# A change to a kernel

A Trainium2 kernel in Tile. Each change is traced through the code before it is run; then its result is given, and at the end why.

## The inputs

From the reference program:

~~~python
D_MODEL = 1024
BATCH = 1
SEQ = 256
DEPTH = 2
GRID_W = 64
CTX_LEN = 256
CHUNK = 128
Q_BLOCK = 128
EPS = 1e-6
ROPE_BASE = 10000.0
ML_HEADS = 4
ML_DQK = D_MODEL // (2 * ML_HEADS)
ML_DV = D_MODEL // (2 * ML_HEADS)
RET_HEADS = 4
RET_DQK = D_MODEL // (2 * RET_HEADS)
RET_DV = D_MODEL // (2 * RET_HEADS)
DA_HEADS = 8
DA_DHEAD = D_MODEL // (2 * DA_HEADS)
DA_DV = 2 * DA_DHEAD
N_GROUPS = 4
EXPERTS_PER_GROUP = 8
N_EXPERTS = N_GROUPS * EXPERTS_PER_GROUP
TOP_K = 2
D_EXPERT = D_MODEL // 2
MOE_BLOCK = 256
N_EVEN = (DEPTH + 1) // 2
N_ODD = DEPTH // 2
EVEN_SPLITS = (ML_HEADS * ML_DQK, ML_HEADS * ML_DQK, ML_HEADS * ML_DV, ML_HEADS * ML_DV,
               2 * ML_HEADS, 2 * ML_HEADS,
               RET_HEADS * RET_DQK, RET_HEADS * RET_DQK, RET_HEADS * RET_DV, RET_HEADS * RET_DV)
EVEN_IN = sum(EVEN_SPLITS)
EVEN_SPLIT_IDX = tuple(int(s) for s in np.cumsum(EVEN_SPLITS)[:-1])
EVEN_MIX_W = ML_HEADS * ML_DV + RET_HEADS * RET_DV
F32 = jnp.float32
~~~

The reference program's inputs, by name, type and shape:

~~~text
x: float32 [1, 256, 1024]
c: float32 [1, 1024]
ctx: float32 [1, 256, 1024]
c_ctx: float32 [1024]
w_mod: float32 [2, 1024, 6144]
b_mod: float32 [2, 6144]
norm1_g: float32 [2, 1024]
norm2_g: float32 [2, 1024]
w_in_even: float32 [1, 1024, 4112]
ml_gate_b: float32 [1, 2, 2, 4]
ml_norm_g: float32 [1, 4, 128]
ret_log_decay: float32 [1, 2, 4]
ret_norm_g: float32 [1, 4, 128]
w_out_even: float32 [1, 1024, 1024]
w_in_odd: float32 [1, 1024, 3072]
da_lambda: float32 [1, 4, 64]
da_norm_g: float32 [1, 8, 128]
w_out_odd: float32 [1, 1024, 1024]
router_g_w: float32 [2, 1024, 4]
router_g_b: float32 [2, 4]
router_e_w: float32 [2, 1024, 32]
router_e_b: float32 [2, 32]
w1: float32 [2, 32, 1024, 512]
w3: float32 [2, 32, 1024, 512]
w2: float32 [2, 32, 512, 1024]
final_norm_g: float32 [1024]
~~~

## The kernel

This version passes the check below. Parts that the changes do not touch are left out, as marked.

~~~python
import itertools
import math
from contextlib import ExitStack
import numpy as np
import concourse.bass as bass
import concourse.tile as tile
from concourse import mybir
from concourse._compat import with_exitstack
F32 = mybir.dt.float32
F32R = mybir.dt.float32r
BF16 = mybir.dt.bfloat16
I32 = mybir.dt.int32
# ... lines 13 to 19 left out
CAP = 64
NEXP = 32
LAM_INIT = 0.8 - 0.6 * math.exp(-0.3)
def _tables():
# ... lines 24 to 28 left out
    cols["iota"] = np.broadcast_to(np.arange(1, CAP + 1, dtype=f), (128, CAP))
# ... lines 30 to 55 left out
    off, at = {}, 0
# ... lines 57 to 63 left out
def tile_backbone(ctx, tc, x, c, ctx_in, c_ctx, w_mod, b_mod, norm1_g, norm2_g, w_in_even, ml_gate_b,
# ... lines 65 to 72 left out
        if DBG is not None and name in DBG:
            nc.sync.dma_start(DBG[name], ap)
    def open_pool(name, bufs=1, side="left", space=None):
# ... lines 76 to 79 left out
    slots, once = [0, 0, 0], []
    keep = open_pool("keep")
# ... lines 82 to 261 left out
        for half in range(2):
# ... lines 263 to 287 left out
        for half in range(2):
# ... lines 289 to 350 left out
        nt = t1 - t0
# ... lines 352 to 372 left out
    class Router:
# ... lines 374 to 510 left out
        def finish(self, rk, idle):
            nt, selb, eg, e = self.nt, self.selb, self.eg, self.e
            for i in range(nt):
                for q in range(i):
                    mm(rk[:, i, :], lhsT=ones_b.to_broadcast([128, 128]), rhs=selb[:, q, :], start=(q == 0), stop=False)
                mm(rk[:, i, :], lhsT=stri_b, rhs=selb[:, i, :], start=(i == 0), stop=True)
            for i in range(nt):
                mm(rk[:, nt, :], lhsT=ones_b.to_broadcast([128, 128]), rhs=selb[:, i, :], start=(i == 0), stop=(i == nt - 1))
            gst, post, got = gs[:, 0:nt], pos[:, 0:nt], go[:, 0:nt]
            V.scalar_tensor_tensor(post, rk[:, 0:nt, :], 1.0, selb[:, 0:nt], op0=ALU.add, op1=ALU.mult)
            for i in range(nt):
                busy(idle, pos[:, i, :], 208)
            def st(name):
                return keep.tile([128, nt], F32, tag=f"r_{name}", name=name)
            def gates():
                V.tensor_scalar(ovf, rk[:, nt, :], CAP + 0.5, None, op0=ALU.is_ge)
                g1, g2 = st("g1"), st("g2")
                V.tensor_reduce(g1, eg, axis=AX.X, op=ALU.add)
                V.scalar_tensor_tensor(g1, e, 1.0, g1, op0=ALU.add, op1=ALU.mult)
                V.reciprocal(g1, g1)
                V.tensor_tensor(g2, e, g1, op=ALU.mult)
                V.tensor_tensor(gst, gst, g1.unsqueeze(2).to_broadcast([128, nt, 32]), op=ALU.mult)
                for i in range(nt):
                    V.scalar_tensor_tensor(gst[:, i], self.sec[:, i], g2[:, i:i + 1], gst[:, i], op0=ALU.mult, op1=ALU.add)
                V.scalar_tensor_tensor(got, post, CAP + 0.5, gst, op0=ALU.is_ge, op1=ALU.mult)
            self.gates = gates
    def row(vec, q, hl, pool, pp, name):
        r = pool.tile([128, D], F32, tag=name, name=name)
        for half, ps in bcast_row(vec, q, hl, pp, "ps"):
            S.activation(r[:, 512 * half:512 * half + 512], ps, AF.Copy)
        return r
    def moe(l, tiles, rt, ahead):
        nt = len(tiles)
        nT = 128 * nt
        nq = 2 if nt == 4 else 1
        vh, vl = rt.vh, rt.vl
        pool = open_pool(f"moe{l}")
        pp = open_pool(f"moeps{l}", space=PSUM)
        w1v = w1[l].rearrange("e (p k) f -> e p k f", k=8)
        w3v = w3[l].rearrange("e (p k) f -> e p k f", k=8)
        w2v = w2[l].rearrange("e (p k) d -> e p k d", k=4)
        sel, xgs, NTMP = {}, {}, 3
        mpool = [open_pool(f"moea{l}")]
        def space(tag, pool=pool):
            return pool.tile([128, 2048], F32R, tag=tag, name="w0")
        at = state["slot"] % len(slots)
        slots[:] = slots[at:] + slots[:at]
        state["slot"] = 0
        slots.append(lambda: space("ws"))
        once[:] = slots
        del once[[n for n, at in enumerate(once) if at == 0][-1]]
        once.insert(7, lambda: space("xg1"))
        extra = [lambda: space("m", mpool[0]), lambda: space("yhl")]
        once.insert(9, extra.pop(l))
        once.insert(11, extra.pop())
        def prep(eg):
            es = slice(4 * eg, 4 * eg + 4)
            sel[eg] = pool.tile([128, nt, 4, CAP], F32R, tag="Pm", bufs=1, name="Pm")
            xgs[eg] = pool.tile([128, 8, 4 * CAP], F32, tag=f"xg{eg % 2}", bufs=1, name="xg")
            return V.tensor_tensor(sel[eg], iota.unsqueeze(1).unsqueeze(1).to_broadcast([128, nt, 4, CAP]),
                                   pos[:, 0:nt, es].unsqueeze(3).to_broadcast([128, nt, 4, CAP]), op=ALU.is_equal)
        def bank(shape, name):
            return pp.tile(shape, F32, tag="x", bufs=4, name=name)
        def gather(eg, kk):
            Pm, xg = sel[eg], xgs[eg]
            pg = bank([128, 2, 4 * CAP], "ga")
            for r in range(2):
                k = 2 * kk + r
                for i in range(nt):
                    rhs = Pm[:, i].rearrange("p e s -> p (e s)")
                    if eg == 0 and i >= nt - 2:
                        mm(pg[:, r, :], lhsT=rt.v[:, i - nt + 2, k, :], rhs=rhs.bitcast(F32), start=(i == 0), stop=(i == nt - 1))
                        continue
                    mm(pg[:, r, :], lhsT=vh[i][:, k, :], rhs=rhs, start=(i == 0), stop=False)
                    mm(pg[:, r, :], lhsT=vl[i][:, k, :], rhs=rhs, start=False, stop=(i == nt - 1))
            S.activation(xg[:, 2 * kk:2 * kk + 2, :], pg, AF.Copy)
        def gated(p):
            Pg = pool.tile([128, nt, 2, CAP], F32, tag="Pg", name="Pg")
            for i in range(nt):
                for q in range(2):
                    e = 2 * p + q
                    V.tensor_scalar(Pg[:, i, q, :], iota, pos[:, i, e:e + 1], gs[:, i, e:e + 1], op0=ALU.is_equal, op1=ALU.mult)
            return Pg
        def spread(Pg):
            gtp = bank([128, nt, 128], "gg")
            for i in range(nt):
                T.transpose(gtp[:, i, :], Pg[:, i].rearrange("p e s -> p (e s)"), ident)
            Gm = pool.tile([128, nt, 128], F32R, tag="Gm", name="Gm")
            S.activation(Gm, gtp, AF.Sign)
            gsl = pool.tile([128, 1], F32, tag="gsl", name="gsl")
            V.tensor_reduce(gsl, gtp.rearrange("p a b -> p (a b)"), axis=AX.X, op=ALU.add)
            return Gm, gsl
        def scatter(Gm, yhl, half, final=False):
            yh, yl = yhl[:, 0, half], yhl[:, 1, half]
            hs = slice(512 * half, 512 * half + 512)
            for i, j in enumerate(tiles):
                sc = bank([128, 512], "sc")
                mm(sc, lhsT=Gm[:, i, :], rhs=yh, start=True, stop=False)
                mm(sc, lhsT=Gm[:, i, :], rhs=yl, start=False, stop=True)
                if nq == 1:
                    V.tensor_tensor(h[j][:, hs], sc, h[j][:, hs], op=ALU.add)
                    yield
                    continue
                tmp = mpool[0].tile([128, 512], F32, tag="tmp", bufs=NTMP, name="tmp")
                V.tensor_tensor(tmp, sc, m5s[0][:, 1 if j < 2 else 0, hs], op=ALU.mult)
                (V if final and half else G).tensor_tensor(h[j][:, hs], h[j][:, hs], tmp, op=ALU.add)
                if final:
                    square(half, j)
                yield
        def square(half, j):
            junk = pool.tile([128, 512], F32, tag="g", bufs=1, name="junk")
            S.activation(junk, h[j][:, 512 * half:512 * half + 512], AF.Square, accum_out=ssq[:, half, j:j + 1])
        m5s = []
        def start():
            mpool.pop().release()
            mpool.append(open_pool(f"moeb{l}"))
            hl = split_rows(mpool[0], msb2, ("tmp", "tmp"), NTMP)
            m5 = mpool[0].tile([128, nq, D], F32, name="m5")
            m5s.append(m5)
            for q in range(nq):
                for half in range(2):
                    ps = bank([128, 512], "bcps")
                    mm(ps, lhsT=sel2[:, 2 + half, q:q + 1].to_broadcast([128, 128]), rhs=hl, start=True, stop=True)
                    S.activation(m5[:, q, 512 * half:512 * half + 512], ps, AF.Copy)
        srcs = []
        late = 2 if nq == 1 else 0
        for e in range(0, NEXP + late, 2):
            if e < NEXP:
                for q in range(2):
                    for half in range(2):
                        srcs += [(w[e + q, :, 4 * half:4 * half + 4, :], (4, 512)) for w in (w1v, w3v)]
            if late <= e < NEXP:
                for kk in range(2):
                    srcs += [(w2v[e + q - late, :, 2 * kk:2 * kk + 2, :], (2, 1024)) for q in range(2)]
        for half in range(late):
            for kk in range(2):
                srcs.append((w2v[NEXP - 2:NEXP, :, 2 * kk:2 * kk + 2, 512 * half:512 * half + 512].rearrange("e p k d -> p e k d"),
                             (2, 2, 512)))
        loaded = []
        def fetch(n):
            for _ in range(min(n, len(srcs))):
                loaded.append(wslot(*srcs.pop(0)))
        def take():
            if not loaded:
                fetch(1)
            return loaded.pop(0)
        def count_overflow():
            novf = pool.tile([128, 1], F32, tag="novf", bufs=1, name="novf")
            V.tensor_reduce(novf, ovf, axis=AX.X, op=ALU.add)
            novi = pool.tile([128, 1], I32, tag="novi", bufs=1, name="novi")
            V.tensor_copy(novi, novf)
            return nc.values_load(novi[0:1, 0:1], min_val=0, max_val=nT * 2 // (CAP + 1))
        def overflow(n_ov):
            ob = pool.tile([128, nt, 128], F32, tag="Pm", bufs=1, name="ob")[:, :, 0:32]
            km = pool.tile([128, 1], F32, tag="okm", bufs=1, name="okm")
            oh = pool.tile([128, 32], F32, tag="Pg", name="ooh")
            eid = pool.tile([128, 1], I32, tag="oid", bufs=1, name="oid")
            gcol = pool.tile([128, nt], F32, tag="ogc", bufs=1, name="ogc")
            def oslot(src):
                v = mpool[0].tile([128, 512], F32, tag="tmp", bufs=NTMP, name="ow")
                nc.sync.dma_start(v, src)
                return v
            with tc.For_i(0, n_ov, 1):
                V.tensor_tensor(oh, ovf, cost, op=ALU.mult)
                V.tensor_reduce(km, oh, axis=AX.X, op=ALU.max)
                V.tensor_scalar(oh, oh, km, None, op0=ALU.is_equal)
                V.tensor_tensor(ovf, ovf, oh, op=ALU.subtract)
                V.tensor_scalar(km, km, -1.0, float(NEXP), op0=ALU.mult, op1=ALU.add)
                V.tensor_copy(eid, km)
                V.tensor_tensor(ob, go[:, 0:nt, :], oh.unsqueeze(1).to_broadcast([128, nt, 32]), op=ALU.mult)
                V.tensor_reduce(gcol, ob, axis=AX.X, op=ALU.add)
                ev = nc.values_load(eid[0:1, 0:1], engines=(mybir.EngineType.SP,), min_val=0, max_val=NEXP - 1)
                for i, j in enumerate(tiles):
# ... lines 684 to 690 left out
                            T.transpose(pt[:, kk, :], vs[:, 4 * half + kk, :], ident)
                        S.activation(xt[:, 4 * half:4 * half + 4, :], pt, AF.Copy)
                    pa = pp.tile([128, 512], F32, tag="f1", bufs=2, name="opa")
                    pb = pp.tile([128, 512], F32, tag="f1", bufs=2, name="opb")
                    for k in range(8):
                        for wv, ps in ((w1v, pa), (w3v, pb)):
                            w = oslot(wv[bass.ds(ev, 1), :, k, :].squeeze(0))
                            mm(ps, lhsT=xt[:, k, :], rhs=w, start=(k == 0), stop=(k == 7))
                    gg = mpool[0].tile([128, 512], F32, tag="tmp", bufs=NTMP, name="og")
                    S.activation(gg, pa, AF.Silu)
                    V.tensor_tensor(gg, gg, pb, op=ALU.mult)
                    gps = bank([128, 4, 128], "ogt")
                    gv = gg.rearrange("s (p k) -> s k p", k=4)
                    for k in range(4):
                        T.transpose(gps[:, k, :], gv[:, k, :], ident)
                    gT = pool.tile([128, 8, 256], F32, tag="xg1", name="ogT").rearrange("p a b -> p (a b)")[:, 0:512].rearrange("p (a b) -> p a b", a=4)
                    S.activation(gT, gps, AF.Copy)
                    y = [pp.tile([128, 512], F32, tag="y", bufs=2, name="oy") for _ in range(2)]
                    for k in range(4):
                        for half in range(2):
                            w = oslot(w2v[bass.ds(ev, 1), :, k, 512 * half:512 * half + 512].squeeze(0))
                            mm(y[half], lhsT=gT[:, k, :], rhs=w, start=(k == 0), stop=(k == 3))
                    for half in range(2):
                        hs = slice(512 * half, 512 * half + 512)
                        tmp = mpool[0].tile([128, 512], F32, tag="tmp", bufs=NTMP, name="otmp")
                        V.scalar_tensor_tensor(tmp, y[half], gcol[:, i:i + 1], m5s[0][:, cq, hs], op0=ALU.mult, op1=ALU.mult)
                        V.tensor_tensor(h[j][:, hs], h[j][:, hs], tmp, op=ALU.add)
        def pe_order():
            order = tc.manual_schedule(engines={mybir.EngineType.PE})
            order.__enter__()
            return order
        def up(p, q, gg):
            xg = xgs[p // 2]
            o1, o3 = (64, 0) if q == 0 else (0, 64)
            f1 = pp.tile([128, 512], F32, tag="f1", bufs=2, name="f1")
            xsl = slice((2 * (p % 2) + q) * CAP, (2 * (p % 2) + q + 1) * CAP)
            for half in range(2):
                if p == 0 and q == 0 and half:
                    for kk in (2, 3):
                        gather(0, kk)
                    with tc.issue_after(chosen.ins):
                        for i in range(nt - 2, nt):
                            rt.low(i, rt.v[:, i - nt + 2])
                wa, wb = take(), take()
                for kk in range(4):
                    k = 4 * half + kk
                    mm(f1[o1:o1 + 64, :], lhsT=xg[:, k, xsl], rhs=wa[:, kk, :], start=(k == 0), stop=(k == 7),
                       tile_position=(0, o1))
                    mm(f1[o3:o3 + 64, :], lhsT=xg[:, k, xsl], rhs=wb[:, kk, :], start=(k == 0), stop=(k == 7),
                       tile_position=(0, o3))
            S.activation(gg[o3:o3 + 64, :], f1[o1:o1 + 64, :], AF.Silu)
            V.tensor_tensor(gg[o3:o3 + 64, :], gg[o3:o3 + 64, :], f1[o3:o3 + 64, :], op=ALU.mult)
        def turn_hidden(gg, tag):
            gps = bank([128, 4, 128], "gt")
            gv = gg.rearrange("s (p k) -> s k p", k=4)
            for k in range(4):
                T.transpose(gps[:, k, :], gv[:, k, :], ident)
            if tag == "g":
                gT = pool.tile([128, 512], F32, tag="g", name="gT")
            else:
                gT = pool.tile([128, 2048], F32R, tag=tag, name="gT").bitcast(F32)[:, 0:512]
            gT = gT.rearrange("p (a b) -> p a b", a=4)
            S.activation(gT, gps, AF.Copy)
            return gT
        def y_banks():
            return [pp.tile([128, 512], F32, tag="y", bufs=2, name="y") for _ in range(2)]
        def down(gT, y):
            for kk in range(2):
                ws = [take(), take()]
                for half in range(2):
                    for r in range(2):
                        k = 2 * kk + r
                        for q in range(2):
                            mm(y[half][64 * q:64 * q + 64, :], lhsT=gT[:, k, 64 * q:64 * q + 64],
                               rhs=ws[q][:, r, 512 * half:512 * half + 512], start=(k == 0), stop=(k == 3),
                               tile_position=(0, 64 * q))
        def down_part(gT, y, half, kk):
            w = take()
            for r in range(2):
                k = 2 * kk + r
# ... lines 771 to 778 stand in the diff
                S.activation(yh, y[half], AF.Copy, scale=gsl)
                V.scalar_tensor_tensor(yl, y[half], gsl, yh.bitcast(F32), op0=ALU.mult, op1=ALU.subtract)
                return
            t = mpool[0].tile([128, 512], F32, tag="tmp", bufs=NTMP, name="tmp")
            V.scalar_tensor_tensor(t, y[half], gsl, m5s[0][:, 0, 512 * half:512 * half + 512], op0=ALU.mult, op1=ALU.mult)
            S.activation(yh, t, AF.Copy)
            V.tensor_tensor(yl, t, yh.bitcast(F32), op=ALU.subtract)
        order = pe_order()
        fetch(12)
        rt.finish(pp.tile([128, nt + 1, 32], F32, tag="f1", bufs=2, name="rank"), bank([128, 512], "idle"))
        chosen = prep(0)
        with tc.issue_after(chosen.ins):
            rt.gates()
        for kk in range(2):
            gather(0, kk)
        npair = NEXP // 2
        ng = npair // 2
        def run(items):
            for _ in items:
                pass
        def some(n):
            for _ in range(n):
                next(pend, None)
        def rest():
            idle = bank([128, 512], "idle")
            for _ in range(4):
                busy(idle, ident[:, 0:32], 352)
        if nq == 2:
            pend = iter(())
            for p in range(npair):
                eg, pi = p // 2, p % 2
                Pg = gated(p)
                gg = pool.tile([128, 512], F32, tag="g", bufs=1, name="g")
                more = eg < ng - 1
                if pi == 0 and more:
                    prep(eg + 1)
                if p == 1:
                    n_ov = count_overflow()
                for q in range(2):
                    up(p, q, gg)
                if p == 1:
                    start()
                some(nt // 2)
                if more:
                    gather(eg + 1, 2 * pi)
                some(nt - 1)
                gT = turn_hidden(gg, "g")
                some(1)
                if more:
                    gather(eg + 1, 2 * pi + 1)
                run(pend)
                Gm, gsl = spread(Pg)
                y = y_banks()
                down(gT, y)
                if p == npair - 1:
                    rest()
                    ahead()
                yhl = split_y()
                for half in range(2):
                    scaled(y, yhl, gsl, half)
                pend = itertools.chain(*[scatter(Gm, yhl, half, p == npair - 1) for half in range(2)])
        else:
            gg = Pg = None
            for p in range(npair):
                eg, pi = p // 2, p % 2
                more = eg < ng - 1
                before, gates = gg, Pg
                gg = pool.tile([128, 512], F32, tag="g", bufs=1, name="g")
                if pi == 0 and more:
                    prep(eg + 1)
                if p == 1:
                    n_ov = count_overflow()
                up(p, 0, gg)
                if p:
                    gT = turn_hidden(before, "yhl")
                up(p, 1, gg)
                if p == 1:
                    start()
                if p:
                    Gm, gsl = spread(gates)
                    y = y_banks()
                    down(gT, y)
                    yhl = split_y()
                    for half in range(2):
                        scaled(y, yhl, gsl, half)
                Pg = gated(p)
                if more:
                    gather(eg + 1, 2 * pi)
# ... lines 867 to 884 stand in the diff
        order = pe_order()
        if nq == 1:
            for j in tiles:
                square(0, j)
            run(scatter(Gm, yhl, 1))
            for j in tiles:
                square(1, j)
        else:
            run(pend)
            idle = bank([128, 512], "idle")
            for j in tiles[0:2]:
                busy(idle, h[j][:, 992:1024], 320)
        order.__exit__(None, None, None)
        pp.release()
        mpool.pop().release()
        pool.release()
    def out_proj(W, z, acc, acctag, out, ready=None, filler=None, kept=None, keeps=None):
        banks = [acc.tile([128, 512], F32, tag=acctag, name="oacc") for _ in z]
        for k in range(8):
            while ready is not None and not ready(k):
                yield (next(filler) if filler else 0.0) or 0.5
            hi, lo = kept[k] if kept else W.take()
            if keeps is not None:
                keeps.append((hi, lo))
            for d, (t0, ah, al) in zip(banks, z):
                sl = slice(t0, t0 + 128)
                mm(d, lhsT=ah[:, k, sl], rhs=hi, start=(k == 0), stop=False)
                mm(d, lhsT=ah[:, k, sl], rhs=lo, start=False, stop=False)
                mm(d, lhsT=al[:, k, sl], rhs=hi, start=False, stop=(k == 7))
            if k < 7:
                yield 0.7 * len(banks)
        for at, d in zip(out, banks):
            at.append(d)
        yield 0.7 * len(banks)
    dk_scale = 128.0 ** -0.5
    NS, NC0, NE0, NC1 = 10, 5, 2, 4
    wsp = open_pool("wsplit")
    rowp = open_pool("rows0")
    accp = open_pool("acc0", bufs=4, space=PSUM)
    pp = open_pool("ps0", bufs=3, space=PSUM)
    mpp = open_pool("mp0", bufs=1, space=PSUM)
    pool = open_pool("p0", side="right")
    modp = open_pool("modp", side="right")
    def s2k(name):
        return pool.tile([128, 512], F32, tag="s2k", bufs=NS, name=name)
    sh0 = modp.tile([128, 2, 8], F32, name="sh0")
    a10 = modp.tile([128, 2, 8], F32, name="a10")
    def t8(tag, name):
        return pool.tile([128, 4, 512], F32, tag="q8" + tag, name=name)
    sel4 = modp.tile([128, 4], F32, name="sel4")
    idv = ident.rearrange("p (v s q) -> p v s q", v=2, s=2)
    V.tensor_tensor(sel4.rearrange("p (v q) -> p v q", v=2), idv[:, :, 0, 0:2], idv[:, :, 1, 0:2], op=ALU.add)
    junk = [t8("a", "nt_a").rearrange("p (j a) b -> p j (a b)", j=2)[:, j, :] for j in range(2)]
    src = norm_tokens(modp, junk, modp.tile([128, 4, 128], F32, name="dg"), pp, "ps")
    we = w_in_even[0]
    W = Weights(wsp, by_columns(we, (0, 512, 1024, 1536, 2064, 2576, 3088, 3600)))
    def space0(kk):
        return pool.tile([128, 4, 512], F32, tag=("q8e", "q8f", "AT", "q8b", "q8c", "q8d")[kk % 6], name="wm")
    wq = [mod_load(0, space0)]
    prow = modp.tile([128, 2, 512], F32, tag="gm", bufs=2, name="prow")[0:48, 0, 0:128]
    nc.sync.dma_start(prow[0:16, :], norm1_g.rearrange("l (k p) -> (l k) p", p=128))
    nc.sync.dma_start(prow[16:20, :], ml_norm_g[0])
    nc.sync.dma_start(prow[20:24, :], ret_norm_g[0])
    nc.sync.dma_start(prow[24:32, :], da_norm_g[0])
    nc.sync.dma_start(prow[32:48, :], b_mod[0, 0:2 * D].rearrange("(k p) -> k p", p=128))
    W.load(1)
    wq += [mod_load(1, space0), mod_load(2, space0)]
    W.load(1)
    uh, ul = split_tokens()
    def norm_columns():
        pt = pp.tile([128, 48], F32, tag="ps", name="pct")
        T.transpose(pt, prow, ident[0:48, 0:48])
        V.tensor_copy(pcol, pt)
        V.tensor_scalar(pcol[:, 40:48], pcol[:, 40:48], 1.0, None, op0=ALU.add)
    def quarter(qd):
        two = [next(src) for _ in range(2)]
        if qd == 0:
            norm_columns()
        mod_quarter(qd, wq[qd], mpp, "mp", pp, sel4, sh0, a10)
        if qd == 0:
# ... lines 965 to 1011 left out
    def gates():
# ... lines 1013 to 1058 left out
        done.add("gates")
# ... lines 1060 to 1079 left out
    def ml_head(hh):
        yield 0.0, 0.0, "gates"
# ... lines 1082 to 1085 left out
        for d in range(2):
# ... lines 1087 to 1099 left out
            run = None
            for n, j in enumerate(order[d]):
                if run is None:
                    V.tensor_scalar(dm[:, j:j + 1], dm[:, j:j + 1], 0.0, None, op0=ALU.max)
                    V.tensor_scalar(bm[:, j:j + 1], bm[:, j:j + 1], 0.0, None, op0=ALU.max)
                else:
                    V.tensor_tensor(dm[:, j:j + 1], dm[:, j:j + 1], run, op=ALU.max)
                    if n < 3:
                        V.tensor_tensor(bm[:, j:j + 1], bm[:, j:j + 1], run, op=ALU.max)
                run = bm[:, j:j + 1]
# ... lines 1110 to 1324 left out
    def gate_task():
        yield 0.0, 0.0, "mk"
        yield from gates()
# ... lines 1328 to 1464 left out
        for half in range(2):
            yield from chunk("k", full, True, True, half)
            yield from chunk("q", (256, 512), True, True, half)
        for half in range(2):
# ... lines 1469 to 1566 left out
    for half in range(2):
        hs = slice(512 * half, 512 * half + 512)
        G.tensor_tensor(o[:, 1, hs], h[3][:, hs], fg[:, hs], op=ALU.mult)
    for half in range(2):
# ... lines 1571 to 1599 left out
~~~

## The check

Each version is built for the chip and then run in the instruction-level simulator with its race detector on. The run must end, and the outputs must be finite and agree with the reference within bounds. A version can fail by a data race, a semaphore race, a deadlock, NaN or inf, wrong values, a read of memory that it has not written, or a refusal by the build. The simulator fills memory that was never written with NaN and refuses most reads of bytes that still belong to an earlier tile. Tile gives a tile its slot at its first write; tiles of one tag take their slots in the order in which the code first writes them, while other ready work may be reordered; a deadlock over slots is found when the kernel is built.

## Change 1, to the kernel above

~~~diff
--- before.py
+++ after.py
@@ -771,8 +771,8 @@
                 for q in range(2):
                     mm(y[half][64 * q:64 * q + 64, :], lhsT=gT[:, k, 64 * q:64 * q + 64], rhs=w[:, q, r, :],
                        start=(k == 0), stop=(k == 3), tile_position=(0, 64 * q))
-        def split_y():
-            return pool.tile([128, 2, 2, 512], F32R, tag="yhl", bufs=1, name="yhl")
+        def split_y(tag="yhl"):
+            return pool.tile([128, 2, 2, 512], F32R, tag=tag, bufs=1, name="yhl")
         def scaled(y, yhl, gsl, half):
             yh, yl = yhl[:, 0, half], yhl[:, 1, half]
             if nq == 2:
@@ -867,18 +867,22 @@
                     gather(eg + 1, 2 * pi + 1)
                 if p == npair - 1:
                     gT = turn_hidden(gg, "xg0")
-                if p:
+                if 0 < p < npair - 1:
                     for half in range(2):
                         run(scatter(Gm, yhl, half))
+            before = Gm, yhl
             Gm, gsl = spread(Pg)
             y = y_banks()
-            yhl = split_y()
+            yhl = split_y("xg1")
             for half in range(2):
                 for kk in range(2):
                     down_part(gT, y, half, kk)
                     if half and not kk:
                         run(scatter(Gm, yhl, 0))
                 scaled(y, yhl, gsl, half)
+                if not half:
+                    for n in range(2):
+                        run(scatter(*before, n))
             rest()
         order.__exit__(None, None, None)
         overflow(n_ov)
~~~

### Trace

1. The diff, hunk by hunk.
   - `split_y(tag="yhl")`: the tag becomes a parameter; shape `[128, 2, 2, 512]` F32R, 8 KiB per partition, `bufs=1`.
   - `if 0 < p < npair - 1`: the trip p = 15 of the `nq == 1` branch no longer scatters pair 14.
   - `before = Gm, yhl`: keeps pair 14's tiles (tags `Gm`, `yhl`) past the loop.
   - `split_y("xg1")`: pair 15's split result moves to tag `xg1` of `pool`.
   - `if not half: ... run(scatter(*before, n))`: pair 14's scatters (banks of tag `x`, `h`) now follow `scaled(..., 0)`.

2. Which calls use the default tag? In the loops, `yhl = split_y()` keeps `yhl`, for both values of `nq`. The `nq == 2` branch is therefore unaltered.

3. Does `xg1` have the size? `xgs[eg]` is `[128, 8, 4 * CAP]` F32 = 8·256·4 = 8192 bytes. The new tile is 2·2·512·4 = 8192 bytes. Space does not grow.

4. Is pair 15's `yhl` blocked at its first write by `xgs[7]`? `tag=f"xg{eg % 2}"` with eg = 7 gives `xg1`. Its readers are the `up` matmuls of pairs 14 and 15, issued before `spread(Pg)` on the manually ordered PE. No gather remains, since `more` is false for eg = 7. The weight slot `space("xg1")` is in `once`, an early use. `gT` of pair 15 takes `xg0`, whose last tile, `xgs[6]`, ended with pair 13. The slot frees before `scaled(..., 0)` writes `yh`.

5. Does holding the old `Gm` form a cycle? `Gm` comes from `pool`, `bufs=1`. The new one's first write, `S.activation(Gm, gtp, AF.Sign)`, must wait for the old tile's release, after the four groups of `scatter(*before, n)`. PE order is: `spread` transposes, `down_part` half 0 twice, four `sc` groups, `down_part` half 1 kk 0, then `scatter(Gm, yhl, 0)`. The `sc` groups need the old `Gm` and the old `yhl`, both written in trip 15. `down_part` half 0 needs `gT`, a weight and a `y` bank; pair 14's `y` banks are freed by its `scaled`. Of what `spread` produces, `scaled(..., 0)` needs only `gsl`, produced by a Vector reduce of `gtp`. The old `sc` groups need nothing that `scaled(..., 0)` writes, and only PE is manually scheduled. No dependence leads from the old scatters back to the new `Gm`.

6. Are there banks for that? Tag `x` has 4 slots. `gtp` keeps one until Sign reads it; sc 1, 2 and 3 may take the others, and sc 4 needs one released by a Vector add of an earlier sc. With slots drawn from the free pool, that closes. A strict rotation would give sc 4 the slot of `gtp`; the free-pool allocation does not force that.

7. Values: for p = 15, `before` holds pair 14's `Gm` and `yhl`; each scatter adds into `h[j]` exactly once, halves 0 and 1. Pair 15's half 0 follows in program order. The sum is complete, with the same addition order.

8. How long does the new tile in `xg1` live? `scatter(Gm, yhl, 0)` reads half 0 inside the loop over halves. Half 1 is not read there. It is read after `order.__exit__(None, None, None)` and `overflow(n_ov)`, in the tail: `if nq == 1: ... run(scatter(Gm, yhl, 1))`. Its release thus depends on matmuls that stand behind `overflow`.

9. Does `overflow` want that slot? Inside `with tc.For_i(0, n_ov, 1)` stands `gT = pool.tile([128, 8, 256], F32, tag="xg1", name="ogT")`, written by `S.activation(gT, gps, AF.Copy)`. Same pool, and `xg1` tiles are made with `bufs=1`. Its write waits for pair 15's `yhl` to be released.

10. Can the half-1 scatter move ahead of the loop? Its matmuls write `sc` banks of tag `x`, after a runtime loop whose transposes write `ogt` banks of the same tag, and tiles of one tag take their slots in the order in which the code first writes them. The loop body is control flow built at compile time whatever `n_ov` is, so even zero trips do not remove the demand. The cycle is: `ogT` in the loop waits for `yhl`'s release; `yhl` waits for `scatter(Gm, yhl, 1)`; that stands after the loop. Before the change, the tile lay in tag `yhl`, which no printed overflow line requests; some of that loop's lines are left out, but the `xg1` request is printed.

11. Do other overflow tags collide with tiles live across it? `Pm`, `Pg`, `tmp`, `f1` and `y` have finished by then; `Gm` is not requested in the printed loop lines. The `y` banks' last readers are both `scaled` calls, before the loop. Only `xg1` closes a cycle.

12. Weighing: deferring pair 14's scatters survives, with the `x` banks as its tightest place. Borrowing `xg1` while half 1 remains unread across `overflow` gives a slot wait that no schedule can satisfy. Forecast: a slot deadlock found when the kernel is built, between `ogT` and pair 15's `yhl`.

Verdict before the run: it deadlocks (chance of passing: 4 in 100).

### Result

The version deadlocked.

~~~text
DeadlockException: Deadlock detected!
Tile x2_11860 (needed by I-11861, InstDMACopy from kernel.py::1565) is waiting for a slot of tag 'x2' (without tag= or offset=, a tile's tag is its name) of pool 'keep' (bufs=1); all of that tag's slots are held by x2_8986.
Tile ogT_11698 (needed by I-11596, BassTileLoopBlock from kernel.py::673) is waiting for a slot of tag 'xg1' of pool 'moe1' (bufs=1); all of that tag's slots are held by yhl_11524.
If the tiles on a line above must be live at the same time, raise bufs= for their tag or give some of them another tag.
  line 1600, in kernel: with tile.TileContext(nc) as tc:
~~~

## Trying a fix

Steps 8 to 10 found it: `ogT_11698`, needed by loop block I-11596, wants `xg1` of `moe1`, held by `yhl_11524`, pair 15's split. `ogT` needs an 8 KiB slot free across `overflow`: `xg0` in both branches; `yhl` would hang `nq == 2`. The `x2` line likely follows.

~~~diff
--- before.py
+++ after.py
@@ -704,5 +704,5 @@
                     for k in range(4):
                         T.transpose(gps[:, k, :], gv[:, k, :], ident)
-                    gT = pool.tile([128, 8, 256], F32, tag="xg1", name="ogT").rearrange("p a b -> p (a b)")[:, 0:512].rearrange("p (a b) -> p a b", a=4)
+                    gT = pool.tile([128, 8, 256], F32, tag="xg0", name="ogT").rearrange("p a b -> p (a b)")[:, 0:512].rearrange("p (a b) -> p a b", a=4)
                     S.activation(gT, gps, AF.Copy)
                     y = [pp.tile([128, 512], F32, tag="y", bufs=2, name="oy") for _ in range(2)]
~~~

Pair 15's `gT` in `xg0` is last read by `down_part`, before the loop, and with `nq == 2` `xgs[6]` ended earlier, so the wait closes without more space. The risk is a left-out overflow tile in `xg0`, likely `xt`; its matmuls end before `ogT` is written, so sharing one slot should work. The message names no wait in trip 15, which favours the `x` banks. A fault behind the deadlock remains possible but unlikely. Chance of passing: 87 in 100.

The patched version passed the check.

The run confirms that `ogT` in `xg0` closes the wait, and that the banks and the late scatters of the whole change hold. The patch cures the fault and undoes no line of the change. That `yhl` would hang with `nq == 2` was not run. The remark on `xt` guesses at left-out lines; if it lies in `xg0`, the two share a slot. The patched version was not run on a chip.

## Why change 1 failed

A tile that is written before a loop block and read after it, by work that cannot be reordered ahead of the block, keeps its slot across that block, so no tile first written inside the block may ask for the same slot when the tag has only one. The rule follows from the order of the code and from the message. Before the change, pair 15's split result lay in `yhl`, which no printed line of `overflow` requests, and `xg1` was free there.

On a chip. The build stops while the instructions are being ordered, so no program exists and nothing reaches a chip.

The trace in hindsight. Steps 8 to 10 decided it, and they hold. Step 3's 8192 bytes recount on both sides. Steps 5 and 6, on the old `Gm` and the four `x` banks, are borne out by the patched version, which keeps the deferred scatters and passes. Step 4's "an early use" rests on `wslot`, whose lines are left out.

To carry over. When a tile is moved to a borrowed tag, find its last reader and check every request for that tag before it, including those inside a runtime loop that stands between the tile's writes and its final reads.
